# A change to a kernel

A Trainium2 kernel in Tile. Each change is traced through the code before it is run; then its result is given, and at the end why.

## The inputs

From the reference program:

~~~python
D_MODEL = 2048
BATCH = 1
SEQ = 256
DEPTH = 1
DEC_BATCH = 8
DEC_SEQ = 1
PAST_LEN = 2048
PAGE_SIZE = 128
HEAD_DIM = 128
NSA_HEADS = 8
NSA_KV_HEADS = 2
NSA_GROUP = NSA_HEADS // NSA_KV_HEADS
NSA_WIDTH = NSA_HEADS * HEAD_DIM
NSA_KV_WIDTH = NSA_KV_HEADS * HEAD_DIM
CMP_LEN = 32
CMP_STRIDE = 16
CMP_R = CMP_LEN // CMP_STRIDE
CMP_HIDDEN = 128
SEL_BLOCK = 64
SEL_TOPK = 16
N_LOCAL_SEL = 2
WINDOW = 512
Q_BLOCK = 128
FORCE_SCORE = 1e4
ALIBI_MAX = 8.0
GDN_HEADS = 8
GDN_DK = 128
GDN_DV = 128
GDN_QK_WIDTH = GDN_HEADS * GDN_DK
GDN_V_WIDTH = GDN_HEADS * GDN_DV
GDN_CONV_CH = 2 * GDN_QK_WIDTH + GDN_V_WIDTH
CONV_W = 4
GDN_CHUNK = 64
EPS = 1e-6
SCALE = HEAD_DIM ** -0.5
SPLITS = (NSA_WIDTH, 2 * NSA_KV_WIDTH, 2 * NSA_KV_WIDTH, 2 * NSA_KV_WIDTH, 3 * NSA_HEADS, NSA_WIDTH,
          GDN_CONV_CH, GDN_HEADS, GDN_HEADS, GDN_V_WIDTH, D_MODEL, D_MODEL)
IN_WIDTH = sum(SPLITS)
kernel_name = "nsa_gated_deltanet_parallel_hybrid_step"
~~~

The reference program's inputs, by name, type and shape:

~~~text
x_prompt: float32 [1, 256, 2048]
x_sample: float32 [8, 1, 2048]
cache_cmp_kv: float32 [1, 160, 128, 2, 2, 128]
cache_slc_kv: float32 [1, 160, 128, 2, 2, 128]
state_win_kv: float32 [1, 8, 512, 2, 2, 128]
state_gdn_S: float32 [1, 8, 8, 128, 128]
state_gdn_conv: float32 [1, 8, 3, 3072]
page_table: int32 [8, 16]
norm_w: float32 [1, 2048]
w_in: float32 [1, 2048, 11816]
q_norm_w: float32 [1, 128]
k_norm_cmp_w: float32 [1, 128]
k_norm_slc_w: float32 [1, 128]
k_norm_win_w: float32 [1, 128]
cmp_w1_k: float32 [1, 2, 16, 128, 128]
cmp_b1_k: float32 [1, 128]
cmp_w2_k: float32 [1, 128, 128]
cmp_w1_v: float32 [1, 2, 16, 128, 128]
cmp_b1_v: float32 [1, 128]
cmp_w2_v: float32 [1, 128, 128]
conv_w: float32 [1, 4, 3072]
a_log: float32 [1, 8]
dt_bias: float32 [1, 8]
gdn_norm_w: float32 [1, 128]
w_pa: float32 [1, 1024, 2048]
w_pb: float32 [1, 1024, 2048]
w_o: float32 [1, 2048, 2048]
~~~

## The kernel

This version passes the check below. Parts that the changes do not touch are left out, as marked.

~~~python
import math
import numpy as np
import concourse.bacc as _bacc
import concourse.bass as bass
import concourse.tile as tile
from concourse import mybir
from concourse.bass_utils import run_bass_kernel_spmd
F32 = mybir.dt.float32
F32R = mybir.dt.float32r
I32 = mybir.dt.int32
AF = mybir.ActivationFunctionType
ALU = mybir.AluOpType
AX = mybir.AxisListType
PSUM = bass.MemoryType.PSUM
DRAM = bass.MemoryType.DRAM
TP = 256
NB = 8
TT = TP + NB
KC = 16
NPG = 16
EPS = 1e-6
SCALE = 128 ** -0.5
BIG = 1e30
NCMP = 127
PAST = 2048
ORDER = "kgkkgkgkkkkkgkkkkkgkkkkkkkkkkGzzggzzgggGGgzzzGzggppppppGpppggppppppgpZZZGZGGZZZZGGGGGGGGPPPPPPPPPPPPPPPP"
class Cols:
    def __init__(self):
        self.at, self.n, self.parts = {}, 0, []
    def add(self, name, a):
        a = np.asarray(a, np.float32)
        a = a.reshape(a.shape[0], -1)
        full = np.zeros((128, a.shape[1]), np.float32)
        full[: a.shape[0]] = a
        self.at[name] = (self.n, a.shape[1])
        self.n += a.shape[1]
        self.parts.append(full)
    def array(self):
        return np.ascontiguousarray(np.concatenate(self.parts, axis=1))
def decode_rows():
    p = np.arange(128)
    i, r = (p % 32) // 4, p % 4
    return 2 * (i % 4) + p // 64, (p // 32) % 2, r, i < 4
def shape_constants():
# ... lines 45 to 61 left out
    c.add("slp", np.broadcast_to(np.tile(slope, 2) / SCALE, (128, 16)))
# ... lines 63 to 90 left out
CST = shape_constants()
# ... lines 92 to 94 left out
PRM = {}
def prm_layout():
    n = 0
    for name, w in (("nw", 16), ("qw", 1), ("kcw", 1), ("b1k", 1), ("b1v", 1), ("gnw", 1), ("alog", 1), ("dtb", 1),
                    ("cw", 96), ("w2k", 128), ("w2v", 128), ("ksw", 128), ("kww", 128)):
        PRM[name] = (n, w)
        n += w
    return n
NPRM = prm_layout()
OUTS = {
# ... lines 105 to 116 left out
UNITS = ([("kvc", j, 1024 + 128 * j) for j in range(4)] + [("q", j, 128 * j) for j in range(8)]
# ... lines 118 to 121 left out
WIN_AT = {(k, j): i for i, (k, j, _) in enumerate(UNITS)}
def program(tc, A):
    nc = tc.nc
    V, S, T, G, SP = nc.vector, nc.scalar, nc.tensor, nc.gpsimd, nc.sync
    ctxs = []
    def pool(name, bufs=1, space=None):
        p = tc.tile_pool(name=name, bufs=bufs, space=space) if space is not None else tc.tile_pool(name=name, bufs=bufs)
        ctxs.append(p)
        return p.__enter__()
    NS = 13
    cp = pool("cp")
    st = pool("st")
    s8 = pool("s8", bufs=NS)
    tp = pool("tp")
    ps_acc = pool("ps_acc", bufs=2, space=PSUM)
    ps_s = pool("ps_s", bufs=2, space=PSUM)
    ps_b = pool("ps_b", bufs=2, space=PSUM)
# ... lines 139 to 143 left out
    def slot(name, shape, dt=F32):
        return s8.tile(shape, dt, tag="s8", name=name)
    def psb(name):
        return ps_s.tile([128, 512], F32, tag="ps", name=name)
    def psc(name):
        return ps_b.tile([128, 512], F32, tag="pb", name=name)
    def psl(name):
        return ps_l.tile([128, 512], F32, tag="pl", name=name)
    PGD, PG, PV = psl, psc, psb
    cst = cp.tile([128, CST.n], F32, name="cst")
    prm = cp.tile([128, NPRM], F32, name="prm")
    ptf = cp.tile([1, NB * NPG], I32, name="ptf")
    pt16 = cp.tile([16, NPG], I32, name="pt16")
    SP.dma_start(ptf, A["ptflat"])
    def C(name, parts=128):
        o, n = C0[name]
        return cst[0:parts, o:o + n]
    def P(name):
        o, n = PRM[name]
        return prm[:, o:o + n]
    ident, ones = C("ident"), C("ones")
    def tr(out, in_):
        n = in_.shape[0]
        T.transpose(out, in_, ident[0:n, 0:n])
    def mm(out, lhsT, rhs, start=True, stop=True, **k):
        T.matmul(out, lhsT, rhs, start=start, stop=stop, **k)
    NA = 5
    def rqk(k, shape):
        return {"tag": "a", "bufs": NA} if math.prod(shape[1:]) > 64 else {"tag": k}
    def rsq(dst, src, sc, ep, shape):
        key = "x".join(map(str, shape[1:]))
        x_ = tp.tile(shape, F32, name="rqx", **rqk("rqx" + key, shape))
        i_ = tp.tile(shape, I32, name="rqi", **rqk("rqi" + key, shape))
        a_ = tp.tile(shape, F32, name="rqa", **rqk("rqa" + key, shape))
        V.tensor_scalar(x_, src, sc, ep, ALU.mult, ALU.add)
        V.tensor_scalar(i_, x_.bitcast(I32), 1, None, ALU.logical_shift_right)
        V.tensor_scalar(dst.bitcast(I32), i_, -1.0, 1597463007.0, ALU.mult, ALU.add)
        for _ in range(3):
            V.tensor_mul(a_, dst, dst)
            V.scalar_tensor_tensor(a_, a_, -0.5, x_, ALU.mult, ALU.mult)
            V.scalar_tensor_tensor(dst, a_, 1.5, dst, ALU.add, ALU.mult)
    xh = st.tile([128, KC, TT], F32R, name="xh", tag="xh")
    xl = st.tile([128, KC, TT], F32R, name="xl", tag="xl")
    hb = cp.tile([128, 2], F32, name="hb")
    rkc = cp.tile([128, 16], F32, name="rkc")
    kcTp = cp.tile([128, 2, 15], F32, name="kcTp")
    vcp = cp.tile([15, 2, 128], F32, name="vcp")
    ssq = cp.tile([128, 2, 8], F32, name="ssq")
    rqs = cp.tile([128, 2, 8], F32, name="rqs")
    srq = cp.tile([128, 2, 8], F32, name="srq")
    qd = cp.tile([128, 2, NB, 4], F32, name="qd")
    knT = cp.tile([128, 2, 2, NB], F32, name="knT")
    sm = cp.tile([128, TT], F32, name="sm")
    smt = cp.tile([128, 2, 72], F32, name="smt")
    gd = cp.tile([128, 64], F32, name="gd")
    grow = cp.tile([128, 2], F32, name="grow")
    acc2 = cp.tile([128, 128], F32, name="acc2")
    cd = cp.tile([128, 24, 3, NB], F32, name="cd")
    cpo = cp.tile([128, 24, 3], F32, name="cpo")
    qss = cp.tile([128, 2, 8], F32, name="qss")
    beh = cp.tile([128, 2, 8], F32, name="beh")
    oD = cp.tile([128, 64], F32, name="oD")
    warm = tp.tile([128, 1], F32, name="warm", tag="na")
# ... lines 207 to 209 left out
    def tick():
        for g in list(active):
            if rest[id(g)] > 1:
                rest[id(g)] -= 1
                continue
            try:
                rest[id(g)] = next(g) or 1
            except StopIteration:
                active.remove(g)
    def start(g):
        active.append(g)
        rest[id(g)] = 1
        return g
    L = {}
    done = {}
    def mark(k):
        done[k] = done.get(k, 0) + 1
    def wait(k, n=1):
        while done.get(k, 0) < n:
            yield
    def g_xnorm():
        G.dma_start(prm, A["prm"])
        V.tensor_scalar(hb[:, 0:1], P("b1k"), 0.5, None, ALU.mult)
        V.tensor_scalar(hb[:, 1:2], P("b1v"), 0.5, None, ALU.mult)
        yield 7
        G.dma_start(cst, A["cst"])
        G.dma_start(pt16[0:8, :], A["pt"])
        G.dma_start(pt16[8:16, :], A["pt"])
        yield 30
        xt = [slot("xt", [128, 8, TT]) for _ in range(2)]
        for i in range(2):
            SP.dma_start(xt[i], A["xT"][:, 8 * i:8 * i + 8, :])
        sq = slot("xsq", [128, 8, TT])
        a2 = [tp.tile([128, TT], F32, name="xa", tag="a", bufs=NA) for _ in range(2)]
        for i in range(2):
            S.activation(sq, xt[i], AF.Square)
            V.tensor_reduce(a2[i], sq.rearrange("p k t -> p t k"), AX.X, ALU.add)
        V.tensor_add(a2[0], a2[0], a2[1])
        yield 5
        pt = psb("xss")
        mm(pt[:, 0:TT], ones, a2[0])
        rx = tp.tile([128, TT], F32, name="rx", tag="a", bufs=NA)
        rsq(rx, pt[:, 0:TT], 1.0 / 2048, EPS, [128, TT])
        yield 9
        for i in range(2):
            for k in range(8):
                kk = 8 * i + k
                V.scalar_tensor_tensor(xt[i][:, k, :], xt[i][:, k, :], P("nw")[:, kk:kk + 1], rx, ALU.mult, ALU.mult)
                if k % 2:
                    yield 12
                if k % 4 == 3:
                    S.activation(xh[:, kk - 3:kk + 1, :], xt[i][:, k - 3:k + 1], AF.Copy)
                    V.tensor_sub(xl[:, kk - 3:kk + 1, :], xt[i][:, k - 3:k + 1], xh[:, kk - 3:kk + 1, :])
                    mark("x")
                    yield 6
    def three(ps, wh, wl, h, l, start, stop, n):
        mm(ps[:, 0:n], wh, h, start=start, stop=False)
        mm(ps[:, 0:n], wh, l, start=False, stop=False)
        mm(ps[:, 0:n], wl, h, start=False, stop=stop)
    class W:
        def __init__(self, src, kc0, unit, first, last, cols=128, operand=None, evac=None):
            self.__dict__.update(locals())
        def load(self):
            self.raw = st.tile([128, 8, self.cols], F32, name="raw", tag="raw", bufs=3)
            SP.dma_start(self.raw, self.src)
        def split(self):
            self.hi = st.tile([128, 8, self.cols], F32R, name="hi", tag="hi", bufs=3)
            self.lo = st.tile([128, 8, self.cols], F32R, name="lo", tag="lo", bufs=3)
            S.activation(self.hi, self.raw, AF.Copy)
            V.tensor_sub(self.lo, self.raw, self.hi)
        def mms(self, part):
            u = self.unit
            if self.first and part == 0:
                u["ps"] = ps_acc.tile([128, 512], F32, tag="acc", name="acc")
            if not self.operand:
                while done.get("x", 0) < (self.kc0 + 4 * part) // 4 + 1:
                    tick()
            h, l = self.operand() if self.operand else (xh, xl)
            for k in range(4 * part, 4 * part + 4):
                three(u["ps"][0:self.cols], self.hi[:, k, :], self.lo[:, k, :], h[:, self.kc0 + k, :],
                      l[:, self.kc0 + k, :], self.first and k == 0, self.last and k == 7, TT)
            if self.last and self.evac and part:
                self.evac(u["ps"])
    w1h, w1l = {}, {}
    class W1:
        def __init__(self, kv, q):
            self.kv, self.q = kv, q
        def load(self):
            self.raw = st.tile([128, 8, 128], F32, name="raw", tag="raw", bufs=3)
            SP.dma_start(self.raw, A["w1"][self.kv, self.q])
        def split(self):
            kv, q = self.kv, self.q
            if q % 2 == 0:
                w1h[kv, q // 2] = s8.tile([128, 8, 2, 128], F32R, tag="s8", name="w1h")
                w1l[kv, q // 2] = s8.tile([128, 8, 2, 128], F32R, tag="s8", name="w1l")
            sl = slice(4 * (q % 2), 4 * (q % 2) + 4)
            h = w1h[kv, q // 2][:, sl].rearrange("p s r e -> p (s r) e")
            l = w1l[kv, q // 2][:, sl].rearrange("p s r e -> p (s r) e")
            S.activation(h, self.raw, AF.Copy)
            V.tensor_sub(l, self.raw, h)
        def mms(self, part):
            pass
    rawc = {}
    def load_pages(kv, b, part):
        if b >= NB:
            kv, b = kv + 1, b - NB
        if kv > 1:
            return
        if part % 2 == 0:
            rawc.setdefault((kv, b), []).append(slot("rawc", [128, 8, 16, 8, 2]))
        src = A["ccmp"].rearrange("k (n d) f -> k n d f", d=128)
        for j in range(4 * part, 4 * part + 4):
            e = (SP, G, S)[j % 3] if kv + b == 0 else (SP, G)[j % 2]
            r = e.value_load(ptf[0:1, b * NPG + j:b * NPG + j + 1], min_val=0, max_val=159)
            e.dma_start(rawc[kv, b][j // 8][:, j % 8].rearrange("p s c g -> p (s c g)"),
                        src[kv, bass.ds(r, 1)].rearrange("o d f -> (o d) f"))
    acc_c = {}
    class CQ:
        def __init__(self, kv, b, s0, s1, prompt):
            self.__dict__.update(locals())
        def load(self):
            if self.s0 + self.kv + self.b == 0:
                for part in range(4):
                    load_pages(0, 0, part)
        def split(self):
            kv, b, s0, s1 = self.kv, self.b, self.s0, self.s1
            n = 256 + 32 * self.prompt
            self.hi = st.tile([128, s1 - s0, n], F32R, name="hi", tag="hi", bufs=3)
            self.lo = st.tile([128, s1 - s0, n], F32R, name="lo", tag="lo", bufs=3)
            for ph in range(2):
                src = rawc[kv, b][ph][:, :, s0:s1].rearrange("p n s c g -> p s n (c g)")
                h = self.hi[:, :, 128 * ph:128 * ph + 128].rearrange("p s (n c) -> p s n c", n=8)
                l = self.lo[:, :, 128 * ph:128 * ph + 128].rearrange("p s (n c) -> p s n c", n=8)
                S.activation(h, src, AF.Copy)
                V.tensor_sub(l, src, h)
            if self.prompt:
                h = self.hi[:, :, 256:].rearrange("p s (c g) -> p s g c", g=2)
                l = self.lo[:, :, 256:].rearrange("p s (c g) -> p s g c", g=2)
                for g in range(2):
                    src = L["kvc"][:, 2 * kv + g, 0:TP].rearrange("p (c s) -> p s c", s=16)[:, s0:s1]
                    S.activation(h[:, :, g], src, AF.Copy)
                    V.tensor_sub(l[:, :, g], src, h[:, :, g])
        def mms(self, part):
            kv, b = self.kv, self.b
            mid = (self.s0 + self.s1) // 2
            if self.s0 == 0 and part == 0:
                acc_c[0] = ps_acc.tile([128, 512], F32, tag="acc", name="acc")
            ps = acc_c[0]
            n = 254 + 32 * self.prompt
            for s in range(mid, self.s1) if part else range(self.s0, mid):
                h, l = self.hi[:, s - self.s0], self.lo[:, s - self.s0]
                for r in range(2):
                    a, c = w1h[kv, s // 8][:, s % 8, r, :], w1l[kv, s // 8][:, s % 8, r, :]
                    three(ps, a, c, h[:, 2 * r:2 * r + n], l[:, 2 * r:2 * r + n],
                          s == 0 and r == 0, s == 15 and r == 1, n)
            if self.s1 == 16 and part:
                if self.prompt:
                    start(g_cmp_fin(kv, None, ps[:, 256:286], 30))
                start(g_cmp_fin(kv, b, ps, 254))
    def g_cmp_fin(kv, b, ps, n):
        nn = n // 2
        y = tp.tile([128, 254], F32, name="cy", tag="a", bufs=NA)
        t = tp.tile([128, 254], F32, name="ct", tag="a", bufs=NA)
        hs = tp.tile([128, 254], F32, name="chs", tag="a", bufs=NA)
        S.activation(y[:, :n], ps[:, :n], AF.Identity, bias=P("b1v" if kv else "b1k"))
        S.activation(t[:, :n], ps[:, :n], AF.Tanh, bias=hb[:, kv:kv + 1], scale=0.5)
        V.scalar_tensor_tensor(hs[:, :n], t[:, :n], 1.0, y[:, :n], ALU.add, ALU.mult)
        hg = hs[:, :n].rearrange("p (c g) -> p g c", g=2)
        yield 4
        p2 = psb("cf")
        if kv == 0:
            mm(p2[:, :n], P("w2k"), hs[:, :n])
            kg = p2[:, :n].rearrange("p (c g) -> p g c", g=2)
            sq = tp.tile([128, 2, 127], F32, name="csq", tag="a", bufs=NA)
            if b is None:
                S.activation(kcTp, kg, AF.Copy)
            else:
                S.activation(L["kcT"][:, b], kg, AF.Copy, scale=P("kcw"))
            S.activation(sq[:, :, :nn], kg, AF.Square)
            yield 8
            p3 = psb("cf")
            if b is None:
                for g in range(2):
                    mm(p3[:, 16 * g:16 * g + 15], ones, sq[:, g, :nn])
                rk = tp.tile([128, 2, 15], F32, name="rk15", tag="rk15")
                rsq(rk, p3[:, 0:32].rearrange("p (g c) -> p g c", g=2)[:, :, 0:15], 1.0 / 128, 4 * EPS, [128, 2, 15])
                V.tensor_mul(kcTp, kcTp, rk)
                V.tensor_scalar(kcTp, kcTp, P("kcw"), P("qw"), ALU.mult, ALU.mult)
            else:
                for g in range(2):
                    mm(p3[0:127, g:g + 1], sq[:, g, :], ones[:, 0:1])
                V.tensor_copy(rkc.rearrange("p (g b) -> p g b", g=2)[0:127, :, b], p3[0:127, 0:2])
                if b == NB - 1:
                    rk = tp.tile([128, 16], F32, name="rk2", tag="rk2")
                    rsq(rk[0:127], rkc[0:127], 1.0 / 128, 4 * EPS, [127, 16])
                    V.tensor_scalar(rkc[0:127], rk[0:127], SCALE, None, ALU.mult)
        else:
            for g in range(2):
                mm(p2[0:nn, 128 * g:128 * g + 128], hg[:, g, :], P("w2v"))
            if "vc" not in L:
                L["vc"] = slot("vc", [128, NB, 2, 128])
            dst = vcp if b is None else L["vc"][0:127, b]
            S.activation(dst, p2[0:nn, 0:256].rearrange("p (g d) -> p g d", g=2), AF.Copy, scale=0.5)
        mark("cp" if b is None else "cd")
    def ev_kvc(j):
        def f(ps):
            if j == 0:
                L["kvc"] = slot("kvc", [128, 4, TT])
            S.activation(L["kvc"][:, j, :], ps[:, 0:TT], AF.Copy)
            if j == 3:
                G.dma_start(A["o_kvc"], L["kvc"])
        return f
    def ev_q(j):
        def f(ps):
            if j == 0:
                L["qT"] = slot("qT", [128, 8, TT])
            S.activation(L["qT"][:, j, :], ps[:, 0:TT], AF.Copy)
            start(g_qstat(j))
        return f
    def g_qstat(h):
        yield
        pt = psb("qtr")
        jk = tp.tile([128, 128], F32, name="jk", tag="jk")
# ... lines 433 to 436 left out
        if h == 7:
# ... lines 438 to 445 left out
            sq = tp.tile([128, 8, NB], F32, name="qsq", tag="qsq")
# ... lines 447 to 450 left out
            rd = tp.tile([128, 64], F32, name="qrd", tag="qrd")
# ... lines 452 to 468 left out
    def ev_kv(w, j):
        def f(ps):
            if "vt" not in L:
                kk = slot("kTa", [128, 2112])
                kn = slot("kn", [128, 2048])
                L["vt"] = kk[:, 1054:2078].rearrange("p (w t g d) -> p w t g d", w=2, t=2, g=2)
                L["kn"] = kn[:, 0:1024].rearrange("p (w t g d) -> p w t g d", w=2, t=2, g=2)
                L["kTa"] = [kk[:, 0:542].rearrange("p (g n) -> p g n", g=2), kk[:, 542:1054].rearrange("p (g n) -> p g n", g=2)]
                V.tensor_copy(L["kTa"][0][:, :, 0:15], kcTp)
                L["kvd"] = kn[0:NB, 1024:2048].rearrange("p (w k g d) -> p w k g d", w=2, k=2, g=2)
            raw = tp.tile([128, TT], F32, name="kvraw", tag="a", bufs=NA)
            S.activation(raw, ps[:, 0:TT], AF.Copy)
            start(g_kv(w, j // 2, j % 2, raw))
        return f
    def g_kv(w, kv, g, raw):
        pt = psb("kvtr")
        for t in range(2):
            tr(pt[:, 128 * t:128 * t + 128], raw[:, 128 * t:128 * t + 128])
        tr(pt[0:NB, 256:384], raw[:, TP:TT])
        nat = L["vt" if kv else "kn"][:, w, :, g, :]
        natd = L["kvd"][:, w, kv, g, :]
# ... lines 490 to 493 left out
        else:
            jk = tp.tile([128, 128], F32, name="jk", tag="jk")
            s3 = tp.tile([128, 3], F32, name="s3", tag="s3")
            r3 = tp.tile([128, 3], F32, name="r3", tag="r3")
# ... lines 498 to 523 left out
    def ev_small(ps):
        start(g_small(ps))
    def g_small(ps):
        V.memset(sm, 0.0)
        t1 = tp.tile([128, TT], F32, name="sm1", tag="a", bufs=NA)
        t2 = tp.tile([128, TT], F32, name="sm2", tag="a", bufs=NA)
        na = tp.tile([128, 1], F32, name="na", tag="na")
# ... lines 531 to 536 left out
        S.activation(t1[q], t1[q], AF.Exp, scale=-1.0)
        S.activation(na[q], P("alog")[q], AF.Exp)
        S.activation(t2[q], t1[q], AF.Ln, bias=1.0)
# ... lines 540 to 546 left out
        x = tp.tile([24, 6, NB, 4], F32, name="gx", tag="a", bufs=NA)
# ... lines 548 to 552 left out
        xp = tp.tile([24, 2, 2, 2, 32], F32, name="gxp", tag="a", bufs=NA)
# ... lines 554 to 562 left out
    def diag(ps, dst, g):
        d = dst[:, 32 * g:32 * g + 32].rearrange("p (b r) -> p b r", r=4)
        return [(d[:, 0:7], ps[:, 0:476].rearrange("p (b c) -> p b c", c=68)[:, :, 32 * g:32 * g + 4], slice(0, 7)),
                (d[:, 7:8], ps[:, 476 + 32 * g:480 + 32 * g].unsqueeze(1), slice(7, 8))]
    def g_dec_cmp():
# ... lines 568 to 570 left out
        SCm = tp.tile([128, 64], F32, name="dcs", tag="dcs")
        E = tp.tile([64, 128], F32, name="dce", tag="zz", bufs=2)
        PT = tp.tile([128, 64], F32, name="dcp", tag="dcp")
        m1 = tp.tile([64, 4], F32, name="dcm", tag="dcm")
# ... lines 575 to 593 left out
        PR = tp.tile([128, 16], F32, name="dpr", tag="dpr")
# ... lines 595 to 606 left out
        imp = tp.tile([16, 32], F32, name="imp", tag="imp")
# ... lines 608 to 618 left out
        rank = tp.tile([16, 32], F32, name="rank", tag="rank")
        V.tensor_reduce(rank[:, 0:30], sa[:, 0], AX.X, ALU.add)
        pf = tp.tile([16, 16], F32, name="pf", tag="pf")
        pb = tp.tile([16, 16, 2], F32, name="pb", tag="pb")
# ... lines 623 to 630 left out
        vb = tp.tile([16, 2, 16], F32, name="vbl", tag="vbl")
# ... lines 632 to 641 left out
        vt = tp.tile([16, 2, 16], F32, name="vt", tag="vt")
# ... lines 643 to 648 left out
        fx = tp.tile([120, 16], F32, name="fx", tag="fx")
        idx = cp.tile([120, 16], I32, name="idx")
# ... lines 651 to 654 left out
        sb_ = cp.tile([128, 16], F32, name="sbias")
# ... lines 656 to 660 left out
    def new_token(w):
        yield from wait("q")
        pr = tp.tile([128, 128], F32, name="ntp", tag="a", bufs=NA)
        V.memset(pr, 0.0)
        for c in range(2):
            o = lambda t: t[:, 64 * c:64 * c + 64].rearrange("p (g x) -> p g x", g=2)[:, :, 0:16].rearrange(
                "p g (i r) -> p g i r", r=4)
            V.tensor_tensor(o(pr), o(L["qdp"]), knT[:, w].rearrange("p g (i c) -> p c g i", c=2)[:, c, :, :, None]
# ... lines 669 to 675 left out
        sn = tp.tile([128, 8], F32, name="ntm", tag=f"ntm{w}")
        ve = tp.tile([128, 128], F32, name="ntv", tag=f"ntv{w}")
# ... lines 678 to 686 left out
        S.activation(sc, sc, AF.Exp, bias=sn[:, 2:3], accum_out=sn[:, 3:4])
# ... lines 688 to 697 left out
    def scores(out, sc, bias):
        n = sc.shape[-1] // len(out)
        for k, ps in enumerate(out):
            V.scalar_tensor_tensor(sc[:, n * k:n * k + n], ps[:, 0:n], SCALE, bias[:, n * k:n * k + n], ALU.mult, ALU.add)
    def qk(ps, i, keys):
        for j in range(4):
            x = keys(j // 2, j % 2)
            mm(ps[32 * j:32 * j + 32, 0:x.shape[-1]], L["qm"][:, j, i, :], x, start=i == 0, stop=i == 3)
    def pt_rows(name, sc, nt, np_):
        P_ = slot(name, [128, 8, 128])
        for t0 in range(0, nt, 4):
            pt = psb("ptr")
            for t in range(4):
                tr(pt[0:np_, 128 * t:128 * t + 128], sc[:, np_ * (t0 + t):np_ * (t0 + t) + np_])
            S.activation(P_[0:np_, t0:t0 + 4, :], pt[0:np_, :].rearrange("p (t c) -> p t c", t=4), AF.Copy)
        return P_
    def pv_part(po, P_, np_, b, ts, nt, val):
        o = 128 * (b % 4)
        for t in ts:
            for g in range(2):
                j, c = 2 * g + t % 2, 2 * (b % 2) + g
                mm(po[32 * j:32 * j + 32, o:o + 128], P_[0:np_, t, 32 * c:32 * c + 32], val(g, t), start=t < 2, stop=t >= nt - 2)
    def pv_take(po, w, b):
        if b % 4 == 3:
            S.activation(L["X", w][:, b - 3:b + 1, :], po.rearrange("p (b d) -> p b d", b=4), AF.Copy)
    def g_dec_win():
# ... lines 724 to 726 left out
        ps = ps_l.tile([128, 512], F32, tag="pl", name="wsc")
        yield from wait(("nt", 1))
        kr = {}
        def load_k(bp):
            w = slot("wk", [128, 2, 2, 513])
            for bl in range(2):
                b = 2 * bp + bl
                SP.dma_start(w[:, bl, :, 0:512], A["winK"][b])
                V.tensor_copy(w[:, bl, :, 512], knT[:, 1, :, b])
                G.dma_start(A["o_wk"][b], w[:, bl, :, 1:513])
            kr[bp] = w
        vr = {}
        def load_v(bp):
            w = slot("wv", [128, 2, 4, 256])
            for bl in range(2):
                b = 2 * bp + bl
                SP.dma_start(w[:, bl], A["winV"][b])
                o = A["o_wv"][b]
                G.dma_start(o[0:127, :], w[1:128, bl, 0, :])
                G.dma_start(o[127:511, :].rearrange("(t p) f -> p t f", p=128), w[:, bl, 1:4, :])
            vr[bp] = w
        load_k(0)
        yield 3
        for bp in range(4):
# ... lines 751 to 754 left out
            yield 3
            qk(ps, bp, lambda bl, g: kr[bp][:, bl, g, 0:512])
        bb = slot("wb", [128, 2, 512])
        V.tensor_tensor(bb[:, 0].rearrange("p (n m) -> p n m", m=64), C("wrow")[:, :, None].to_broadcast([128, 8, 64]),
# ... lines 759 to 765 left out
        P_ = pt_rows("wP", sc, 4, 128)
        L["X", 1] = slot("X1", [128, NB, 128])
        for b in range(NB):
            if b % 2 == 0 and b < 6:
                load_v(b // 2 + 1)
            if b % 4 == 0:
                po = PV("pvo")
            if b % 2 == 0:
                yield 2
            pv_part(po, P_, 128, b, range(4), 4, lambda g, t: vr[b // 2][:, b % 2, t, 128 * g:128 * g + 128])
            pv_take(po, 1, b)
        yield 5
        pt = psb("smo")
        o = pt[:, 0:64].rearrange("p (g b r) -> p g b r", g=2, b=NB)
        gx = C("gath").rearrange("p (g b r) -> p g b r", g=2, b=NB)
        mm(pt[:, 0:64], acc2, C("perm"), start=True, stop=False)
        for w in range(2):
            for b in range(NB):
                mm(o[:, :, b, :], L["X", w][:, b, :], gx[:, :, b, :], start=False, stop=w * b == 7)
        V.tensor_add(oD, oD, pt[:, 0:64])
        del L["X", 0], L["X", 1]
        mark("oD")
    def g_dec_slc():
        yield from wait("idx")
        yield from wait(("kv", 0), 4)
        ps = [ps_l.tile([128, 512], F32, tag="pl", name="gsc") for _ in range(2)]
        yield from wait(("nt", 0))
        def gather(name, src, b):
            w = slot(name, [128, 2, 8, 128])
            for g in range(2):
                G.indirect_dma_start(out=w[0:120, g].rearrange("p t d -> p (t d)"), out_offset=None, in_=A[src],
                                     in_offset=bass.IndirectOffsetOnAxis(
                                         ap=L["idx"][:, g * 8 + b:g * 8 + b + 1], axis=0))
            return w
        GP, VP = 1, 1
# ... lines 801 to 804 left out
        for b in range(NB):
# ... lines 806 to 810 left out
            for g in range(2):
                for half in range(2):
                    pt = psb("gtr")
                    for t in range(4):
                        tr(pt[:, 120 * t:120 * t + 120], kr[b][0:120, g, 4 * half + t, :])
                    o = kt[b % 2][:, g, 480 * half:480 * half + 480]
                    if half:
                        V.tensor_copy(o, pt[:, 0:480])
                    else:
# ... lines 820 to 822 left out
            if b % 2:
                yield 2
                for half in range(2):
                    qk(ps[half], b // 2, lambda bl, g: kt[bl][:, g, 480 * half:480 * half + 480])
        bb = slot("sb", [128, 2, 960])
        V.tensor_tensor(bb[:, 0].rearrange("p (t n m) -> p t n m", t=8, n=15),
# ... lines 829 to 836 left out
        P_ = pt_rows("sP", sc, 8, 120)
        L["X", 0] = slot("X0", [128, NB, 128])
        yield 2
        for b in range(NB):
# ... lines 841 to 844 left out
            yield 2
            pv_part(po, P_, 120, b, range(8), 8, lambda g, t: vr[b][0:120, g, t, :])
            pv_take(po, 0, b)
            vr[b] = None
        yield
        mark("slc")
    def g_attn():
# ... lines 852 to 858 left out
        z = tp.tile([128, 2, 8, 15], F32, name="pz", tag="pz")
        m = tp.tile([128, 16], F32, name="pm", tag="pm")
        den = tp.tile([128, 16], F32, name="pd", tag="pd")
        b15 = C("base15").rearrange("p (t n) -> p t n", t=2)
        yield 5
        def cmp_soft(g):
            hs = slice(4 * g, 4 * g + 4)
            zg = z[:, :, hs, :]
            v = lambda a: a.rearrange("p (t h) -> p t h", t=2)[:, :, hs]
            mg, dg = v(m), v(den)
            wide = lambda a: a[:, :, :, None].to_broadcast([128, 2, 4, 15])
            V.tensor_reduce(mg, zg, AX.X, ALU.max)
            V.tensor_scalar(mg, mg, -1e20, None, ALU.max)
# ... lines 872 to 879 left out
        def qk_soft(g, w, r):
# ... lines 881 to 886 left out
            zz = tp.tile([128, 384], F32, name="zz", tag="zz", bufs=2)
            mx = tp.tile([128, 2], F32, name="mx", tag="mx", bufs=2)
            dn = tp.tile([128, 2], F32, name="dn", tag="dn", bufs=2)
# ... lines 890 to 904 left out
            for t, (a, b) in enumerate(tt):
                S.activation(zz[:, a:b], zz[:, a:b], AF.Copy, scale=dn[:, t:t + 1])
            if w == 0 and r == 3:
                cmp_soft(g)
            return zz
        at = {}
        def transp(g, w, r, zz):
            if r == 0:
                at[w] = slot("PTt", [128, 4, 4, 128])
            if r == 3:
                p2 = psc("pct")
                for i in range(4):
                    tr(p2[0:15, 128 * i:128 * i + 128], z[:, w, 4 * g + i, :])
                S.activation(at[w][0:15, 3], p2[0:15, :].rearrange("p (a q) -> p a q", a=4), AF.Copy)
            p2 = psc("pst")
            for i in range(3):
                tr(p2[:, 128 * i:128 * i + 128], zz[:, 128 * i:128 * i + 128])
            S.activation(at[w][:, 0:3, r, :], p2[:, 0:384].rearrange("p (a q) -> p a q", a=3), AF.Copy)
        def pv(g):
            pf = [at[w][:, 0:3].rearrange("p a r q -> p a (r q)") for w in range(2)]
            for t in range(2):
                po = psc("po")
                mm(po, vcp[:, g, :], at[t][0:15, 3].rearrange("p r q -> p (r q)"), start=True, stop=False)
                for w in range(2):
                    mm(po, vt[:, w, 0, g, :], pf[w][:, t], start=False, stop=t == 0 and w == 1)
                    if t == 1:
                        mm(po, vt[:, w, 1, g, :], pf[w][:, 2], start=False, stop=w == 1)
                S.activation(oA[:, 4 * g:4 * g + 4, 128 * t:128 * t + 128], po.rearrange("p (r q) -> p r q", r=4), AF.Copy)
        steps = [(g, w, r) for g in range(2) for r in range(4) for w in range(2)]
        zs = {}
        for i in range(len(steps) + 3):
            if i >= 3 and steps[i - 3][1:] == (1, 3):
                pv(steps[i - 3][0])
            if 2 <= i < len(steps) + 2:
# ... lines 939 to 964 left out
    def g_conv(j):
        k, h = j // 8, j % 8
        r = L["qkv", k]
        a = tp.tile([128, 256], F32, name="ca", tag="cv", bufs=2)
        th = tp.tile([128, 256], F32, name="cth", tag="cv2", bufs=2)
# ... lines 970 to 973 left out
        S.activation(th, a, AF.Tanh, scale=0.5)
# ... lines 975 to 983 left out
        elif k == 0:
            sq = tp.tile([128, 256], F32, name="qsq2", tag="cv2", bufs=2)
# ... lines 986 to 991 left out
            if h == 7:
                t = tp.tile([128, 2, 8], F32, name="qst", tag="qst")
                rsq(t, qss, 1.0, 4 * EPS, [128, 2, 8])
                V.tensor_scalar(qss, t, SCALE, None, ALU.mult)
        elif h % 2:
# ... lines 997 to 1001 left out
            jk = tp.tile([128, 128], F32, name="jk", tag="jk")
            s2 = tp.tile([128, 2, 2], F32, name="cs2", tag="cs2")
            r2 = tp.tile([128, 2, 2], F32, name="cr2", tag="cr2")
# ... lines 1005 to 1018 left out
    def g_gdn():
# ... lines 1020 to 1025 left out
        dec = tp.tile([128, 2, 8], F32, name="dec", tag="dec")
        kds = tp.tile([128, 2, 8], F32, name="kds", tag="kds")
        bed = tp.tile([128, 2, 8], F32, name="bed", tag="bed")
        edl = tp.tile([128, 8, 2], F32, name="edl", tag="edl")
# ... lines 1030 to 1042 left out
        for h in range(9):
            if h < 8:
# ... lines 1045 to 1047 left out
                er = tp.tile([128, 256], F32, name="er", tag="a", bufs=NA)
                S.activation(er, pr[:, 0:256], AF.Exp)
                l1 = tp.tile([128, 2, 128], F32, name="l1", tag="a", bufs=NA)
                l2 = tp.tile([128, 2, 128], F32, name="l2", tag="a", bufs=NA)
# ... lines 1052 to 1076 left out
        ad = dp.tile([8, 16, 16, 16], F32, name="ad")
        td = dp.tile([2, 8, 16, 16, 16], F32, name="td")
# ... lines 1079 to 1081 left out
        U = slot("U", [128, 2, 8, 128])
        prod = slot("prod", [128, 1536])
        TI = prod[:, 1024:1536].rearrange("p (h j) -> p h j", j=32)
# ... lines 1085 to 1107 left out
        quads = [(t, hg) for t in range(2) for hg in range(2)]
        def first(w, t, hg):
            p1 = PG("inv")
            for hh in range(4):
# ... lines 1112 to 1127 left out
        def second(w, t, hg, p1):
            n = 64 if w == 64 else 128
            P1 = tp.tile([128, 256], F32, name="P1", tag="a", bufs=NA)
            S.activation(P1[0:n], p1[0:n, 0:256], AF.Copy)
            if w == 64:
                T1 = tp.tile([128, 256], F32, name="T1", tag="a", bufs=NA)
                S.activation(T1[0:64], p1[0:64, 256:512], AF.Copy)
                inv = lambda pr, h: T1[0:64, 64 * (h % 4):64 * (h % 4) + 64]
            elif w == 32:
                for c in range(2):
# ... lines 1138 to 1140 left out
            if w < 64:
                inv = lambda pr, h: TI[pr, 8 * t + h, :]
            return P1, inv
        def third(w, t, hg, P1, inv):
            p2 = PG("inv")
            nc_ = 64 // w
            for hh in range(4):
                for c in range(nc_):
                    pr = slice(2 * w * c, 2 * w * c + max(w, 32))
                    o = 64 * hh + w * c
                    mm(p2[pr, o:o + w], inv(pr, 4 * hg + hh), P1[pr, o:o + w])
            for c in range(nc_):
                pr = slice(2 * w * c, 2 * w * c + w)
                V.tensor_scalar(U[pr, t, 4 * hg:4 * hg + 4, 2 * w * c + w:2 * w * c + 2 * w],
                                p2[pr, 0:256].rearrange("p (h c j) -> p h c j", h=4, c=nc_)[:, :, c, :], -1.0, None, ALU.mult)
        for w in (16, 32, 64):
            held = None
            for q in range(5):
                if q < 4:
                    p1 = first(w, *quads[q])
                    yield 3
                if held:
# ... lines 1163 to 1169 left out
        for h in range(8):
            kb = tp.tile([128, 2, 128], F32, name="kbe", tag="a", bufs=NA)
# ... lines 1172 to 1186 left out
        for t in range(2):
# ... lines 1188 to 1198 left out
            for hg in range(2):
# ... lines 1200 to 1206 left out
                for hh in range(4):
                    h = 4 * hg + hh
                    if t:
                        mm(po[:, 128 * hh:128 * hh + 128], qTg[:, h, tok], Sg[:, h, :], start=True, stop=False)
                    mm(po[:, 128 * hh:128 * hh + 128], aT[:, t, h, :], vn[:, h, :], start=t == 0, stop=True)
                yield
# ... lines 1213 to 1224 left out
        so = tp.tile([128, 2, 8], F32, name="so", tag="so")
        ro = tp.tile([128, 2, 8], F32, name="ro", tag="ro")
        jk = tp.tile([128, 128], F32, name="jk", tag="jk")
# ... lines 1228 to 1246 left out
    def g_gdn_dec():
        yield from wait("conv", 24)
        states = {}
        def state(b0):
            states[b0] = slot("sst", [128, 2, 8, 128])
            S.dma_start(states[b0], A["stS"][b0 // 2])
# ... lines 1253 to 1256 left out
        cv = tp.tile([128, 24, NB], F32, name="dcv", tag="a", bufs=NA)
        th = tp.tile([128, 24, NB], F32, name="dth", tag="a", bufs=NA)
# ... lines 1259 to 1266 left out
        S.activation(th, cv, AF.Tanh, scale=0.5)
        V.scalar_tensor_tensor(cv, th, 1.0, cv, ALU.add, ALU.mult)
        sq = tp.tile([128, 16, NB], F32, name="dsq", tag="dsq", bufs=2)
        S.activation(sq, cv[:, 0:16], AF.Square)
        x = tp.tile([72, 2, 64], F32, name="dx", tag="dsq", bufs=2)
        V.memset(x, 0.0)
        eg8 = tp.tile([128, NB], F32, name="eg8", tag="eg8")
        S.activation(eg8[32:40], sm[32:40, TP:TT], AF.Exp)
        for i, src in enumerate((eg8[32:40], sm[64:72, TP:TT])):
            a = 32 + 32 * i
            V.tensor_tensor(x[a:a + 8, i].rearrange("p (h b) -> p h b", h=8),
                            C("dm")[a:a + 8].rearrange("p (h b) -> p h b", h=8),
                            src[:, None, :].to_broadcast([8, 8, NB]), ALU.mult)
        yield 5
        pt = PGD("dg")
        mm(pt[:, 0:128], ones, sq.rearrange("p h b -> p (h b)"))
        mm(pt[:, 128:256], ones[0:72, :], x.rearrange("p a c -> p (a c)"))
        r = tp.tile([128, 128], F32, name="dr", tag="dsq", bufs=2)
        rsq(r, pt[:, 0:128], 1.0, 4 * EPS, [128, 128])
        eb = tp.tile([128, 2, 64], F32, name="deb", tag="deb")
        S.activation(eb, pt[:, 128:256].rearrange("p (a c) -> p a c", a=2), AF.Copy)
        f64 = lambda a: a.rearrange("p h b -> p (h b)")
        qk = cv[:, 0:16]
        V.scalar_tensor_tensor(f64(cv[:, 0:8]), f64(cv[:, 0:8]), SCALE, r[:, 0:64], ALU.mult, ALU.mult)
        V.tensor_mul(f64(cv[:, 8:16]), f64(cv[:, 8:16]), r[:, 64:128])
        q, k, v = f64(cv[:, 0:8]), f64(cv[:, 8:16]), f64(cv[:, 16:24])
        wq = tp.tile([128, 80, 2], F32, name="wq", tag="wq")
        V.memset(wq[:, 64:80], 0.0)
        u = tp.tile([128, 64], F32, name="du", tag="dcp")
        kq = tp.tile([128, 64], F32, name="dkq", tag="qsq")
# ... lines 1297 to 1305 left out
        od = tp.tile([128, 64], F32, name="dod", tag="dod")
        vn = tp.tile([128, 64], F32, name="dvn", tag="dvn")
        hb3 = lambda a: a.rearrange("p (h b) -> p h b", h=8)
        yield 2
        for b0 in range(0, NB, 2):
# ... lines 1311 to 1316 left out
            rows = [tp.tile([128, 256], F32, name="swr", tag="a", bufs=NA) for _ in range(2)]
# ... lines 1318 to 1323 left out
            pv = p5.rearrange("p (b h x) -> p x b h", b=2, h=8)
            a3 = lambda t: t.rearrange("p (h b) -> p b h", h=8)[:, b0:b0 + 2]
            V.tensor_sub(a3(vn), a3(u), pv[:, 0])
            V.tensor_mul(a3(od), a3(vn), a3(kq))
# ... lines 1328 to 1344 left out
            if b0 + 4 < NB:
                state(b0 + 4)
        so = tp.tile([128, 64], F32, name="dso", tag="qrd")
        S.activation(so, od, AF.Square)
        yield
        p5 = PGD("dn")
        mm(p5[:, 0:64], ones, so)
        ro = tp.tile([128, 64], F32, name="qrd", tag="qrd")
        rsq(ro, p5[:, 0:64], 1.0 / 128, EPS, [128, 64])
        V.scalar_tensor_tensor(hb3(od), hb3(od), P("gnw"), hb3(ro), ALU.mult, ALU.mult)
        L["od"] = hb3(od)
        mark("odec")
    hl = {}
    def ev_z(w, j):
        def f(ps):
            if j == 0:
                hl["h", w] = s8.tile([128, 8, TT], F32R, tag="s8", name="oh")
                hl["l", w] = s8.tile([128, 8, TT], F32R, tag="s8", name="ol")
            while not done.get("oB" if w else "oA"):
                tick()
            o = L["oB" if w else "oA"]
            t = tp.tile([128, TT], F32, name="zt", tag="a", bufs=NA)
            S.activation(t, ps[:, 0:TT], AF.Tanh, scale=0.5)
            V.scalar_tensor_tensor(t, t, 1.0, ps[:, 0:TT], ALU.add, ALU.mult)
            V.scalar_tensor_tensor(t, t, 0.5, o[:, j, :], ALU.mult, ALU.mult)
            S.activation(hl["h", w][:, j, :], t, AF.Copy)
            V.tensor_sub(hl["l", w][:, j, :], t, hl["h", w][:, j, :])
            if j == 7:
                del L["oB" if w else "oA"]
        return f
    gate = {}
    def ev_gate(w, j):
        def f(ps):
            if j % 8 == 0:
                gate[w, j // 8] = slot("gate", [128, 8, TT])
            S.activation(gate[w, j // 8][:, j % 8, :], ps[:, 0:TT], AF.Tanh, scale=0.5)
        return f
    def ev_y(w, n):
        def f(ps):
            g0 = gate[0, n // 8][:, n % 8, :]
            if w == 0:
                V.scalar_tensor_tensor(g0, g0, 1.0, ps[:, 0:TT], ALU.add, ALU.mult)
                return
            if n == 0:
                L["mh"] = st.tile([128, KC, TT], F32R, name="mh", tag="xh")
                L["ml"] = st.tile([128, KC, TT], F32R, name="ml", tag="xl")
            t = tp.tile([128, TT], F32, name="yt", tag="a", bufs=NA)
            V.scalar_tensor_tensor(t, gate[w, n // 8][:, n % 8, :], 1.0, ps[:, 0:TT], ALU.add, ALU.mult)
            V.tensor_add(t, t, g0)
            S.activation(L["mh"][:, n, :], t, AF.Copy)
            V.tensor_sub(L["ml"][:, n, :], t, L["mh"][:, n, :])
        return f
    def ev_o(n):
        def f(ps):
            if n % 8 == 0:
                L["xr"] = slot("xr", [128, 8, TT])
                SP.dma_start(L["xr"], A["xT"][:, n:n + 8, :])
            x = L["xr"][:, n % 8, :]
            V.scalar_tensor_tensor(x, ps[:, 0:TT], 0.5, x, ALU.mult, ALU.add)
            if n % 4 == 3 and n < 15:
                S.dma_start(A["o_y"][:, n - 3:n + 1, :], L["xr"][:, n % 8 - 3:n % 8 + 1, :])
            elif n > 12:
                k = 3 if n == 14 else 1
                if n > 13:
                    S.dma_start(A["o_y"][:, n - k + 1:n + 1, :], L["xr"][:, n % 8 - k + 1:n % 8 + 1, :])
        return f
    halves = []
    def proj(kind, j, ev):
        u = {}
        i = WIN_AT[kind, j]
        halves.append(W(A["win"][i, 0], 0, u, True, False))
        halves.append(W(A["win"][i, 1], 8, u, False, True, evac=ev))
    def at_end(fn):
        h = halves[-1]
        old = h.mms
        def f(part):
            old(part)
            if part:
                fn()
        h.mms = f
    W1_AT = {(0, 0, 0): [(0, 0)], (0, 0, 1): [(0, 1)], (0, 0, 2): [(0, 2)], (0, 0, 3): [(0, 3)],
             (0, 7, 2): [(1, 0), (1, 1)], (1, 0, 0): [(1, 2), (1, 3)]}
    P0 = ((4,), (5, 6), (7, 8), (9,))
    for kv in range(2):
        for b in range(NB):
            prompt = b == (7, 2)[kv]
            cuts = (0, 3, 6, 8, 11, 14, 16) if prompt else (0, 4, 8, 12, 16)
            for q in range(len(cuts) - 1):
                for w in W1_AT.get((kv, b, q), ()):
                    halves.append(W1(*w))
                halves.append(CQ(kv, b, cuts[q], cuts[q + 1], prompt))
                if q < 4:
                    parts = [4 * b + q + 6] if kv + b else P0[q]
                    at_end(lambda kv=kv, parts=parts: [load_pages(kv, i // 4, i % 4) for i in parts])
            if kv == 0 and b == 5:
                for j in range(4):
                    proj("kvc", j, ev_kvc(j))
    def g_seq(*gens):
        for g in gens:
            yield from g()
    def g_oa():
        yield from wait("attn")
        yield from wait("oD", 2)
        for g in range(2):
            V.tensor_copy(L["oA"][:, 4 * g:4 * g + 4, TP:TT],
                          oD.rearrange("p (g b r) -> p g r b", g=2, r=4)[:, g])
        mark("oA")
    def yhalf(w, n):
        halves.append(W(A["wpab"][n, w], 0, {}, True, True, operand=lambda: (hl["h", w], hl["l", w]), evac=ev_y(w, n)))
    for j in range(8):
        proj("q", j, ev_q(j))
    u = {}
    halves.append(W(A["wsm"][0], 0, u, True, False, cols=72))
    halves.append(W(A["wsm"][1], 8, u, False, True, cols=72, evac=ev_small))
    for w, kind in ((0, "kvs"), (1, "kvw")):
        for j in range(4):
            proj(kind, j, ev_kv(w, j))
            if w == 0 and j == 0:
                at_end(lambda: start(g_seq(g_dec_cmp, g_dec_slc, g_dec_win, g_oa)))
    at_end(lambda: start(g_attn()))
    qkv = iter([*range(8, 16), *range(8), *range(16, 24)])
    at = dict(k=qkv, g=iter(range(16)), G=iter(range(16)), z=iter(range(8)), Z=iter(range(8)), p=iter(range(16)),
              P=iter(range(16)))
    for i, c in enumerate(ORDER):
        j = next(at[c])
        if c == "k":
            proj("qkv", j, ev_qkv(j))
            if j == 23:
                at_end(lambda: start(g_gdn_dec()))
                at_end(lambda: start(g_gdn()))
        elif c in "gG":
            proj("g" + "ab"[c == "G"], j, ev_gate(int(c == "G"), j))
        elif c in "zZ":
            proj("z" + "ab"[c == "Z"], j, ev_z(int(c == "Z"), j))
        else:
            yhalf(int(c == "P"), j)
    for n in range(16):
        u = {}
        for i in range(2):
            halves.append(W(A["wo"][n, i], 8 * i, u, i == 0, i == 1, operand=lambda: (L["mh"], L["ml"]),
                            evac=ev_o(n) if i else None))
    LOAD, SPL = 4, 2
    n = len(halves)
    gx = start(g_xnorm())
    L["kcT"] = slot("kcT", [128, NB, 2, 127])
    for i in range(-LOAD, n):
        if 0 <= i + LOAD < n:
            halves[i + LOAD].load()
        if 0 <= i + SPL < n:
            halves[i + SPL].split()
        for part in range(2):
            if i >= 0:
                halves[i].mms(part)
            if i >= -1:
                tick()
    while active:
        tick()
    for c in reversed(ctxs):
        c.__exit__(None, None, None)
def arrays(x_prompt, x_sample, cache_cmp_kv, cache_slc_kv, state_win_kv, state_gdn_S, state_gdn_conv, page_table,
           norm_w, w_in, q_norm_w, k_norm_cmp_w, k_norm_slc_w, k_norm_win_w, cmp_w1_k, cmp_b1_k, cmp_w2_k,
           cmp_w1_v, cmp_b1_v, cmp_w2_v, conv_w, a_log, dt_bias, gdn_norm_w, w_pa, w_pb, w_o):
    ac = np.ascontiguousarray
    f = lambda a: np.asarray(a)
    m = {}
    x = np.concatenate([f(x_prompt)[0], f(x_sample)[:, 0]], axis=0)
    m["xT"] = ac(x.reshape(TT, KC, 128).transpose(2, 1, 0))
    m["cst"] = C1
    m["tri30"] = TRI30
    pt = f(page_table)
    m["pt"] = ac(pt)
    m["ptflat"] = ac(pt.reshape(1, -1))
    prm = np.zeros((128, NPRM), np.float32)
    def put(name, a):
        o, n = PRM[name]
        prm[:, o:o + n] = a
# ... lines 1521 to 1536 left out
    m["win"] = ac(w[:, cols].reshape(2, 8, 128, len(UNITS), 128).transpose(3, 0, 2, 1, 4))
    ws = np.zeros((2048, 72), np.float32)
    ws[:, 0:24] = w[:, 2560:2584]
    ws[:, 32:40] = w[:, 6680:6688]
    ws[:, 64:72] = w[:, 6688:6696]
    m["wsm"] = ac(ws.reshape(2, 8, 128, 72).transpose(0, 2, 1, 3))
    pab = np.stack([f(w_pa)[0], f(w_pb)[0]])
    m["wpab"] = ac(pab.reshape(2, 8, 128, 16, 128).transpose(3, 0, 2, 1, 4))
# ... lines 1545 to 1558 left out
def build(m):
    nc = _bacc.Bacc("TRN2", target_bir_lowering=False, num_devices=1, dynamic_dma_scratch_size=8192)
    A = {}
    for k, a in m.items():
        A[k] = nc.dram_tensor(k, a.shape, mybir.dt.from_np(a.dtype), kind="ExternalInput").ap()
    for k, s in OUTS.items():
        A[k] = nc.dram_tensor(k, s, F32, kind="ExternalOutput").ap()
    with tile.TileContext(nc, schedule_with_timeline_sim=True) as tc:
        program(tc, A)
    nc.finalize()
    return nc
# ... lines 1570 to 1589 left out
def kernel(**inputs):
    m = arrays(**inputs)
    nc = build(m)
    r = run_bass_kernel_spmd(nc, [m], core_ids=[0])
    return results(r.results[0])
~~~

## The check

Each version is built for the chip and then run in the instruction-level simulator with its race detector on. The run must end, and the outputs must be finite and agree with the reference within bounds. A version can fail by a data race, a semaphore race, a deadlock, NaN or inf, wrong values, a read of memory that it has not written, or a refusal by the build. The simulator fills memory that was never written with NaN and refuses most reads of bytes that still belong to an earlier tile. Tile gives a tile its slot at its first write; tiles of one tag take their slots in the order in which the code first writes them, while other ready work may be reordered; a deadlock over slots is found when the kernel is built. The race detector takes semaphore waits and drains, with what follows from them, as order. Queue order serves between TensorE's matmuls and transposes, except in the row-tile case below; on another engine it does not order a compute instruction's write after an earlier compute instruction's read, whatever the distance. It also counts as data races, when nothing orders them, two engines on one PSUM bank and 32-partition quadrant, reads included; two matmuls from different row tiles of one tiling mode into one bank and quadrant; and two Pool instructions in which different Q7 cores both read or both write the same 16 partitions, the cores being counted from each operand's start partition. A wait on an engine's compute instruction covers its earlier compute instructions. Most reads of SBUF or PSUM bytes last written under another tensor's name are refused, padding included.

## Change 1, to the kernel above

~~~diff
--- before.py
+++ after.py
@@ -297,6 +297,9 @@
         def load(self):
             self.raw = st.tile([128, 8, 128], F32, name="raw", tag="raw", bufs=3)
             SP.dma_start(self.raw, A["w1"][self.kv, self.q])
+            if self.kv + self.q == 0:
+                for part in range(2):
+                    load_pages(0, 0, part)
         def split(self):
             kv, q = self.kv, self.q
             if q % 2 == 0:
@@ -324,13 +327,49 @@
             e.dma_start(rawc[kv, b][j // 8][:, j % 8].rearrange("p s c g -> p (s c g)"),
                         src[kv, bass.ds(r, 1)].rearrange("o d f -> (o d) f"))
     acc_c = {}
+    class CH:
+        def __init__(self, half, s0, s1):
+            self.__dict__.update(locals())
+        def load(self):
+            if self.half == 0 and self.s0 == 0:
+                for part in (2, 3):
+                    load_pages(0, 0, part)
+        def split(self):
+            half, s0, s1 = self.half, self.s0, self.s1
+            n = 128 + 2 * half
+            self.hi = st.tile([128, s1 - s0, n], F32R, name="hi", tag="hi", bufs=3)
+            self.lo = st.tile([128, s1 - s0, n], F32R, name="lo", tag="lo", bufs=3)
+            raw = rawc[0, 0]
+            if half:
+                src = raw[0][:, 7, s0:s1, 7]
+                S.activation(self.hi[:, :, 0:2], src, AF.Copy)
+                V.tensor_sub(self.lo[:, :, 0:2], src, self.hi[:, :, 0:2])
+            src = raw[half][:, :, s0:s1].rearrange("p n s c g -> p s n (c g)")
+            h, l = (a[:, :, n - 128:n].rearrange("p s (n c) -> p s n c", n=8) for a in (self.hi, self.lo))
+            S.activation(h, src, AF.Copy)
+            V.tensor_sub(l, src, h)
+        def mms(self, part):
+            s0, s1 = self.s0, self.s1
+            if self.half + s0 + part == 0:
+                acc_c[0] = ps_acc.tile([128, 512], F32, tag="acc", name="acc")
+            ps = acc_c[0]
+            o, n = (126, 128) if self.half else (0, 126)
+            mid = (s0 + s1) // 2
+            for s in range(mid, s1) if part else range(s0, mid):
+                h, l = self.hi[:, s - s0], self.lo[:, s - s0]
+                for r in range(2):
+                    a, c = w1h[0, s // 8][:, s % 8, r, :], w1l[0, s // 8][:, s % 8, r, :]
+                    hr, lr = h[:, 2 * r:2 * r + n], l[:, 2 * r:2 * r + n]
+                    mm(ps[:, o:o + n], a, hr, start=s == 0 and r == 0, stop=False)
+                    mm(ps[:, o:o + n], a, lr, start=False, stop=False)
+                    mm(ps[:, o:o + n], c, hr, start=False, stop=s == 15 and r == 1)
+            if self.half and s1 == 16 and part:
+                start(g_cmp_fin(0, 0, ps, 254))
     class CQ:
         def __init__(self, kv, b, s0, s1, prompt):
             self.__dict__.update(locals())
         def load(self):
-            if self.s0 + self.kv + self.b == 0:
-                for part in range(4):
-                    load_pages(0, 0, part)
+            pass
         def split(self):
             kv, b, s0, s1 = self.kv, self.b, self.s0, self.s1
             n = 256 + 32 * self.prompt
@@ -1422,11 +1461,14 @@
             if part:
                 fn()
         h.mms = f
-    W1_AT = {(0, 0, 0): [(0, 0)], (0, 0, 1): [(0, 1)], (0, 0, 2): [(0, 2)], (0, 0, 3): [(0, 3)],
-             (0, 7, 2): [(1, 0), (1, 1)], (1, 0, 0): [(1, 2), (1, 3)]}
-    P0 = ((4,), (5, 6), (7, 8), (9,))
+    W1_AT = {(0, 7, 2): [(1, 0), (1, 1)], (1, 0, 0): [(1, 2), (1, 3)]}
+    first = (((0, 0), (0, 1)), (0, 0, 8), ()), (((0, 2), (0, 3)), (0, 8, 16), (4,)), ((), (1, 0, 6), (5, 6)), \
+        ((), (1, 6, 11), (7, 8)), ((), (1, 11, 16), (9,))
+    for ws, unit, parts in first:
+        halves += [W1(*w) for w in ws] + [CH(*unit)]
+        at_end(lambda parts=parts: [load_pages(0, i // 4, i % 4) for i in parts])
     for kv in range(2):
-        for b in range(NB):
+        for b in range(kv == 0, NB):
             prompt = b == (7, 2)[kv]
             cuts = (0, 3, 6, 8, 11, 14, 16) if prompt else (0, 4, 8, 12, 16)
             for q in range(len(cuts) - 1):
@@ -1434,7 +1476,7 @@
                     halves.append(W1(*w))
                 halves.append(CQ(kv, b, cuts[q], cuts[q + 1], prompt))
                 if q < 4:
-                    parts = [4 * b + q + 6] if kv + b else P0[q]
+                    parts = [4 * b + q + 6]
                     at_end(lambda kv=kv, parts=parts: [load_pages(kv, i // 4, i % 4) for i in parts])
             if kv == 0 and b == 5:
                 for j in range(4):
~~~

### Trace

1. The diff, hunk by hunk.
- `W1.load`: `W1(0,0)` now issues `load_pages(0,0,0)` and `(0,0,1)`, which fill the s8 tile `rawc[0,0][0]`.
- New class `CH` for kv 0, b 0: `load` issues parts 2 and 3 (`rawc[0,0][1]`); `split` writes tags "hi" and "lo" of `st`; `mms` accumulates in one `ps_acc` tile, columns 0:126 for half 0 and 126:254 for half 1.
- `CQ.load` becomes `pass`.
- Schedule: `W1_AT` loses its kv 0 entries; `first` lays out nine halves; the loop skips (0,0); `P0` goes.
- `parts = [4 * b + q + 6]` without the `P0` branch.

2. Order of the halves. Index 0 W1(0,0), 1 W1(0,1), 2 CH(0,0,8), 3 W1(0,2), 4 W1(0,3), 5 CH(0,8,16), 6 CH(1,0,6), 7 CH(1,6,11), 8 CH(1,11,16), 9 CQ(0,1,0,4). Half k loads at i = k-4, splits at i = k-2 and multiplies at i = k. `range(kv == 0, NB)` is 1..7 for kv 0 and 0..7 for kv 1.

3. Are the pages and weights written before they are read? Parts 0 and 1 go out at i = -4, parts 2 and 3 at i = -2 (load of index 2). CH(0,0,8) splits at i = 0 from `raw[0]`; CH(1,0,6) splits at i = 4 from `raw[0]` and `raw[1]`. `w1h[0,0]` is filled at i = -2 and -1 and first read at i = 2; `w1h[0,1]` at i = 1 and 2, first read at i = 5. For b = 1: part 4 after index 5, parts 5 and 6 after index 6, part 7 after index 7. Index 9 splits at i = 7 before `halves[7].mms`, so part 7 (pages 12 to 15 of `rawc[0,1][1]`) is traced after that split.

Check against the passing code: there the halves were W1, CQ alternating, CQ q=0..3 at indices 1, 3, 5, 7, part 7 went out after index 5, and CQ(0,1,0,4) at index 8 split at i = 6. Part 7 came first. Now `halves[9].split()` runs at i = 7, and the `at_end` of index 7, `(7, 8)`, runs later in that same trip. `CQ.split` reads `rawc[kv, b][ph][:, :, s0:s1]` for ph = 1, all eight pages. At that point part 6 (after index 6, i = 6) has created `rawc[0,1][1]` and loaded j = 8..11 into n = 0..3; n = 4..7 have no write yet.

4. Recount of the indices, since this would decide the first fault. `first` entry 1: two W1 and one CH, indices 0, 1, 2, parts (). Entry 2: indices 3, 4, 5, parts (4,). Entry 3: index 6, (5, 6). Entry 4: index 7, (7, 8). Entry 5: index 8, (9,). Index 9 is CQ(0,1,0,4). In the loop, `halves[i + SPL].split()` stands above `halves[i].mms(part)`; with i = 7 the split of index 9 is traced first and `load_pages(0, 1, 3)` second. The count holds. `S.activation(h, src, AF.Copy)` with ph = 1 reads `rawc[0,1][1][:, 4:8, 0:4]` before any DMA under that name has written it. Tile orders by trace order, so the DMA of part 7 is placed after this read as a write after a read, on every schedule.

5. What do those bytes hold? The s8 tag has 13 slots of 8 KiB or more. Tiles first written by then: rawc[0,0] twice, four w1 tiles, rawc[0,1] twice, and from `g_xnorm` up to `xt` twice and `xsq`; `kcT` is written later. `g_xnorm` yields 7 and 30 ticks first, at two ticks a trip from i = -1, so by i = 6 it has not reached `xt`. That makes `rawc[0,1][1]` the eighth tile of the tag, within 13 slots. Its unwritten pages are either fresh memory, filled with NaN, or bytes under another name; both are reads of memory the kernel has not written. The pool lines 139 to 143 are left out.

6. Slots of "hi" and "lo", bufs=3. Largest new tile: CH(0,0,8), 8 x 128 x 4 = 4096 bytes, equal to `W`'s. Half 1: 6 x 130 x 4 = 3120 bytes. W1 takes no hi slot; at most three halves lie between split and mms. No cycle and no growth. Tag "raw": W1 loads at i = -4, -3, -1, 0, splits at -2, -1, 1, 2; the fourth load follows the first split, so three slots serve.

7. Column arithmetic of CH. A column is 16 n + 2 c + g within a half. Half 0: n = 126, r = 1 reads 2:128 of 128. Half 1: tile columns 0:2 are `raw[0][:, 7, s0:s1, 7]`, global columns 126 and 127; columns 2:130 are global 128..255. With n = 128, r = 0 reads 0:128 (global 126..253), r = 1 reads 2:130. Output column 126 + x gets global 126 + x + 2r, as CQ computed. Every column of hi and lo is written. Offsets 126 and counts 126, 128 are even.

8. Two groups in one bank. Half 1 has `start=s == 0 and r == 0` again, at index 6. The Trainium skill, "PSUM — Partial Sum Buffer", states that a first matmul clears the written-bits over the bank and quadrants but not the data, and that matmuls start and complete in program order. Half 0's group ended at index 5 with s = 15, r = 1, and no later matmul writes columns 0:126. Its sums stay readable. Half 1 overwrites 126:254 and then adds. `g_cmp_fin(0, 0, ps, 254)` starts only after index 8, part 1, so ScalarE reads the bank after the last matmul. Closed.

9. Engine neighbours. The `value_load` of `ptf` now comes after the first `w1` DMA on SP; `ptf` is loaded at the top and Tile tracks it. The rotation `(SP, G, S)[j % 3]` is unchanged. `CQ.load` carried only the page loads, which moved. Later pages: CQ(0,1,q) loads parts 10..13 after indices 9..12; CQ(0,2,0,4) at index 13 splits at i = 11 and needs parts 8..11, the last issued at i = 10. That spacing is sound; only b = 1 lost its margin.

10. Weighing. Indexing, slots and the PSUM groups close. The split of CQ(0,1,0,4) reads pages 12 to 15 of batch 1, `s` 0 to 3, before `load_pages(0, 1, 3)` is traced, on every schedule. The run is expected to stop on that unwritten read; should the read be let through, NaN would follow in `acc`. The forecast is a read of unwritten memory.

Verdict before the run: it reads memory that it has not written, or goes out of bounds (chance of passing: 3 in 100).

### Result

The version read memory that it had not written, or went out of bounds.

~~~text
RuntimeError: Attempt to read data for sbuf tensor rawc_541 (id: 54) accessed memory that's partially uninitialized
~~~

## Trying a fix

Steps 3 and 4 found this. `rawc_541` fits the tile `rawc[0,1][1]`; 541 and id 54 only name it, and "partially uninitialized" matches its pages 4 to 7, which await part 7. The repair must issue parts 4 to 7 by the end of index 6.

~~~diff
--- before.py
+++ after.py
@@ -1463,6 +1463,6 @@
         h.mms = f
     W1_AT = {(0, 7, 2): [(1, 0), (1, 1)], (1, 0, 0): [(1, 2), (1, 3)]}
-    first = (((0, 0), (0, 1)), (0, 0, 8), ()), (((0, 2), (0, 3)), (0, 8, 16), (4,)), ((), (1, 0, 6), (5, 6)), \
-        ((), (1, 6, 11), (7, 8)), ((), (1, 11, 16), (9,))
+    first = (((0, 0), (0, 1)), (0, 0, 8), ()), (((0, 2), (0, 3)), (0, 8, 16), (4, 5)), ((), (1, 0, 6), (6, 7)), \
+        ((), (1, 6, 11), (8,)), ((), (1, 11, 16), (9,))
     for ws, unit, parts in first:
         halves += [W1(*w) for w in ws] + [CH(*unit)]
~~~

Parts 6 and 7 now end index 6, so all of `rawc[0,1]` is traced at i = 6, before the split at i = 7. Batch 2 keeps its order: parts 8 to 11 end indices 7 to 10, its split comes at i = 11. No tile is created earlier than the count of eight in step 5 at index 6, so 13 slots still serve. The remaining risk is a fault in `CH` that the stop hid. Chance of passing: 88 in 100.

The patched version passed the check.

The run confirms that loading all of `rawc[0,1]` by the end of index 6 clears the stop, and that the check finds no fault in `CH` behind it; the patched version was not run on a chip. The patch cures the fault and keeps the whole change, with parts 5 and 7 each issued one half earlier. Moving part 7 alone into the tuple of index 6 would also put it before the split. The bound given in the try, the end of index 6, holds for loads hung on `at_end`; `halves[i + LOAD].load()` stands above the split in its trip, so a page load issued from the `load` of index 11, at i = 7, would also be traced in time.

## Why change 1 failed

Tile orders the accesses to a tile as the code traces them, so a read traced before its DMA is not ordered after it. In this code, within one trip `halves[i + SPL].split()` is traced before the loads that `at_end` hangs on `halves[i].mms`. In the original kernel `P0` put part 7 one trip ahead of the reader's split.

A chip would be harmed too (not run): the code copies stale SBUF bytes into `hi` and `lo`, and the matmuls add them into batch 1's compressed keys.

The trace in hindsight. Steps 3 and 4 decided it, and they hold. Step 9 presents the place of the `value_load` as new, but in the original kernel it already followed the first `w1` DMA on SP (`W1(0, 0)` loaded at i = -4, the pages at i = -3). Step 5 left open whether the bytes were fresh or stood under another name; "partially uninitialized" points to fresh memory, which agrees with its count of eight tiles in 13 slots. The patched version keeps `CH` unchanged, so its pass bears out the column arithmetic of step 7 and the two groups in one bank of step 8. The NaN fallback in step 10 was not run.

To carry over. When units are added to or regrouped in a loop where `split` runs `SPL` trips ahead of `mms`, recount for each load hung on `at_end` the trip in which it is traced. It must come before the trip in which the first reader of that tile splits, because within one trip the split is traced first.
